# A change to a kernel

A Trainium2 kernel in raw Bass for eight cores. Each change is traced through the code before it is run; then its result is given, and at the end why.

## The inputs

From the reference program:

~~~python
D_MODEL = 1024
BATCH = 8
SEQ = 2048
DEPTH = 1
SSM_WIDTH = D_MODEL // 2
SSM_GROUP = 16
SSM_GROUPS = SSM_WIDTH // SSM_GROUP
SSM_STATE = 64
N_HEADS = 8
HEAD_DIM = 64
ATTN_WIDTH = N_HEADS * HEAD_DIM
KV_DIM = HEAD_DIM
IDX_HEADS = 4
IDX_DIM = 64
INDEX_TOPK = 256
Q_BLOCK = 128
N_BRANCH = 2
D_FF = -(-8 * D_MODEL // (3 * 256)) * 256
RMS_EPS = 1e-6
DT_MIN = 1e-3
DT_MAX = 1e-1
IN_SIZES = (SSM_WIDTH, ATTN_WIDTH, KV_DIM, KV_DIM, IDX_HEADS * IDX_DIM, IDX_DIM, IDX_HEADS, N_BRANCH * D_MODEL)
IN_COLS = sum(IN_SIZES)
IN_SPLITS = tuple(int(s) for s in np.cumsum(IN_SIZES)[:-1])
def setup_inputs(seed: int = 0) -> dict:
    key = jax.random.key(seed)
    ks = jax.random.split(key, 24)
    f32 = jnp.float32
    nrm = lambda k, shape, s: jax.random.normal(k, shape, f32) * s
    gain = lambda k, shape: 1.0 + 0.02 * jax.random.normal(k, shape, f32)
    Ld = DEPTH
    G, N, P = SSM_GROUPS, SSM_STATE, SSM_GROUP
    a_im = jnp.broadcast_to(math.pi * jnp.arange(N, dtype=f32), (Ld, G, N)) + 0.01 * jax.random.normal(ks[4], (Ld, G, N), f32)
    log_dt = jax.random.uniform(ks[5], (Ld, G), f32, math.log(DT_MIN), math.log(DT_MAX))
    return {
        "x": jax.random.normal(ks[0], (BATCH, SEQ, D_MODEL), f32),
        "norm1_g": gain(ks[1], (Ld, D_MODEL)),
        "w_in": nrm(ks[2], (Ld, D_MODEL, IN_COLS), D_MODEL ** -0.5),
        "A_re": -0.5 + 0.01 * jax.random.normal(ks[3], (Ld, G, N), f32),
        "A_im": a_im,
        "log_dt": log_dt,
        "B_re": nrm(ks[6], (Ld, G, N, P), (2 * P) ** -0.5),
        "B_im": nrm(ks[7], (Ld, G, N, P), (2 * P) ** -0.5),
        "C_re": nrm(ks[8], (Ld, G, P, N), (2 * N) ** -0.5),
        "C_im": nrm(ks[9], (Ld, G, P, N), (2 * N) ** -0.5),
        "D_skip": nrm(ks[10], (Ld, SSM_WIDTH), 1.0),
        "w_glu": nrm(ks[11], (Ld, SSM_WIDTH, SSM_WIDTH), SSM_WIDTH ** -0.5),
        "b_glu": nrm(ks[12], (Ld, SSM_WIDTH), 0.01),
        "q_norm_g": gain(ks[13], (Ld, HEAD_DIM)),
        "k_norm_g": gain(ks[14], (Ld, KV_DIM)),
        "idx_k_norm_g": gain(ks[15], (Ld, IDX_DIM)),
        "w_proj_ssm": nrm(ks[16], (Ld, SSM_WIDTH, D_MODEL), SSM_WIDTH ** -0.5),
        "w_proj_attn": nrm(ks[17], (Ld, ATTN_WIDTH, D_MODEL), ATTN_WIDTH ** -0.5),
        "w_out": nrm(ks[18], (Ld, D_MODEL, D_MODEL), D_MODEL ** -0.5),
        "norm2_g": gain(ks[19], (Ld, D_MODEL)),
        "w_ffn_gate": nrm(ks[20], (Ld, D_MODEL, D_FF), D_MODEL ** -0.5),
        "w_ffn_up": nrm(ks[21], (Ld, D_MODEL, D_FF), D_MODEL ** -0.5),
        "w_ffn_down": nrm(ks[22], (Ld, D_FF, D_MODEL), D_FF ** -0.5),
    }
~~~

## The kernel

This version passes the check below. Parts that the changes do not touch are left out, as marked.

~~~python
import math
import numpy as np
import concourse.bass as bass
import concourse.mybir as mybir
from concourse.bass_utils import run_bass_kernel_spmd
# ... lines 6 to 11 stand in the diff
L = 2048
D = 1024
NT = L // 128
DFF = 2816
NFC = DFF // 128
EPS = 1e-6
TM = 16
NM = L // TM
NS = 7
NEG = -30000.0
KSEL = 256
W_SCALE = (4 ** -0.5) * (64 ** -0.5)
class Region:
    def __init__(self, arena, start, end):
        self.arena, self.start, self.end, self.cur = arena, start, end, start
    def take(self, shape, dt):
        n = int(np.prod(shape[1:]))
        esz = 4 if dt in (F32, I32) else 2
        nb = (n * esz + 63) // 64 * 64
        off = self.cur
        self.cur += nb
        assert self.cur <= self.end, ("region overflow", shape, self.cur, self.end)
        v = self.arena[:, off // 2: off // 2 + (n * esz) // 2]
        if dt != BF16:
            v = v.bitcast(dt)
        if len(shape) == 3:
            v = v.rearrange("p (a b) -> p a b", a=shape[1])
        elif len(shape) == 4:
            v = v.rearrange("p (a b c) -> p a b c", a=shape[1], b=shape[2])
        elif len(shape) == 5:
            v = v.rearrange("p (a b c d) -> p a b c d", a=shape[1], b=shape[2], c=shape[3])
        if shape[0] < 128:
            v = v[0:shape[0]]
        return v
class Sig:
    def __init__(self, nc, name, plan):
        self.sem = nc.alloc_semaphore(name)
# ... lines 49 to 51 left out
    def up(self, key=None, n=1):
        self.n += n
        if key is not None:
            self.marks[key] = self.n
        return n
    def at(self, key):
        return self.plan[key] if self.plan is not None else 1
def build_pass(plans):
    nc = bass.Bass("TRN2", target_bir_lowering=False)
    sigs = {}
    def sig(name):
        s = Sig(nc, name, None if plans is None else plans[name])
        sigs[name] = s
        return s
    def din(name, shape):
        return nc.dram_tensor(name, list(shape), F32, kind="ExternalInput").ap()
# ... lines 68 to 92 left out
    arena = nc.alloc_sbuf_tensor("arena", [128, ARENA_BYTES // 2], BF16)
    psall = nc.alloc_psum_tensor("psall", [128, 8 * 512], F32)
    ps = [psall[:, i * 512:(i + 1) * 512] for i in range(8)]
# ... lines 96 to 102 left out
    RD_ = Region(arena, 102400, 130048)
# ... lines 104 to 114 left out
    yaT = ygT
# ... lines 116 to 121 left out
    wsg = RD_.take([128, NT, 4], F32)
    w_in_v = w_in.rearrange("(kc p) n -> p kc n", p=128)
    def tsl(tt):
        return slice(tt * 128, (tt + 1) * 128)
# ... lines 126 to 169 left out
    def phase_ab():
        S = Region(arena, OVER0, SCR1)
# ... lines 172 to 229 left out
        def act(e):
# ... lines 231 to 238 left out
            e.dma_start(out=AI, in_=A_im.rearrange("(st g2) n -> (g2 n) st", g2=2), allow_slow_non_contiguous=True).then_inc(lam_in.sem, 16)
            e.dma_start(out=AR, in_=A_re.rearrange("(st g2) n -> (g2 n) st", g2=2), allow_slow_non_contiguous=True).then_inc(lam_in.sem, 16)
# ... lines 241 to 247 left out
            for tt in range(NT):
# ... lines 249 to 251 left out
                e.activation(out=xnT[:, :, tsl(tt)], in_=psb(6 + tt % 2), func=AF.Copy).then_inc(xt.sem, xt.up(tt))
                if tt % 4 == 3:
                    for ct in range(4):
                        n = tt - 3 + ct
                        e.wait_ge(umm.sem, umm.at(n))
                        e.activation(out=uTp[:, ct, :, 32 * (tt // 4):32 * (tt // 4) + 32], in_=ps[2 + ct].rearrange("p (m j) -> p j m", j=16), func=AF.Copy).then_inc(uev.sem, uev.up(n))
# ... lines 258 to 260 left out
                if tt == 3:
                    e.wait_ge(ct_mm.sem, ct_mm.at("all"))
                    e.activation(out=CTr, in_=ps[0][:, 0:256].rearrange("p (s c) -> p s c", s=16), func=AF.Copy)
                    e.activation(out=CTi, in_=ps[0][:, 256:512].rearrange("p (s c) -> p s c", s=16), func=AF.Copy).then_inc(ac.sem, ac.up("ct"))
# ... lines 265 to 272 left out
        def chain(e):
# ... lines 274 to 285 left out
            e.tensor_tensor(out=EXK, in0=XD.unsqueeze(1).to_broadcast([128, 17, 16]), in1=IOK[:, 0:17].unsqueeze(2).to_broadcast([128, 17, 16]), op=ALU.mult).then_inc(ch.sem, ch.up())
# ... lines 287 to 363 left out
        def dve(e):
# ... lines 365 to 376 left out
            def norm(tt):
                b = tt % 3
                e.wait_ge(sqs.sem, sqs.at(tt))
                e.reciprocal(out=rs1[:, tt:tt + 1], in_=rt1[:, tt:tt + 1]).then_inc(rcp.sem, rcp.up(tt))
# ... lines 381 to 393 left out
        def pool(e):
# ... lines 395 to 404 left out
            e.tensor_copy(out=RHO, in_=RHO1.unsqueeze(2).to_broadcast([128, 16, 128])).then_inc(po.sem, po.up("rho"))
            e.wait_ge(po.sem, po.at("rho"))
            e.memset(RHO[:, :, 0:1], 0.0).then_inc(po.sem, po.up())
        def sp(e):
            e.dma_start(out=xbuf[0], in_=x[tsl(0), :]).then_inc(x_in[0].sem, 16)
            e.dma_start(out=g1b, in_=norm1_g.to_broadcast([128, D])).then_inc(g1_in.sem, 16)
            for tt in range(1, 4):
                e.dma_start(out=xbuf[tt], in_=x[tsl(tt), :]).then_inc(x_in[tt].sem, 16)
            for tt in range(4, NT):
                e.wait_ge(xn.sem, xn.at(tt - 4))
                e.dma_start(out=xbuf[tt % 4], in_=x[tsl(tt), :]).then_inc(x_in[tt % 4].sem, 16)
            for ct in range(4):
                e.wait_ge(uev.sem, uev.at(12 + ct))
                e.dma_start(out=scr_u[tsl(ct)], in_=uTp[:, ct]).then_inc(scr_w.sem, 16)
            e.wait_ge(scr_w.sem, 64)
            for k in range(16):
                i_ = 15 - k
                e.dma_start(out=U2[16 * (k % 8):16 * (k % 8) + 16, k // 8, :, :],
                            in_=bass.AP(scr_u.tensor, i_ * 128, [[2048, 16], [32768, 32], [1, 128]])).then_inc(u2_in.sem, 16)
# ... lines 424 to 429 left out
    def phase_s5():
# ... lines 431 to 447 left out
        di = sig("s5_di")
# ... lines 449 to 465 left out
        def pe(e):
# ... lines 467 to 472 left out
            for hf in range(2):
                e.wait_ge(w_ev.sem, w_ev.at(4 * hf + 3))
                for g in range(16):
                    pr, g2 = (16 * hf + g) // 2, g % 2
                    rows = slice(64 * g2, 64 * g2 + 64)
                    c0 = 2048 * hf + g2 * 1024 + (g // 2) * 128
# ... lines 479 to 482 left out
            for hf in range(2):
                e.wait_ge(k_ev.sem, k_ev.at(hf))
                for g in range(16):
                    pr, g2 = (16 * hf + g) // 2, g % 2
                    rows = slice(64 * g2, 64 * g2 + 64)
                    c0 = 2048 * hf + g2 * 1024 + (g // 2) * 128
# ... lines 489 to 505 left out
            for ct in range(4):
# ... lines 507 to 512 left out
                for g8 in range(8):
# ... lines 514 to 516 left out
                    for hj in range(2):
                        c0 = 2048 * (ct % 2) + g2 * 1024 + (g8 // 2) * 256 + hj * 128
# ... lines 519 to 539 left out
        def act(e):
            for blk in range(8):
                h, ri, ph = blk // 4, blk // 2 % 2, blk % 2
                e.wait_ge(w_tr.sem, w_tr.at(blk))
                e.activation(out=WT[:, h, ri, 8 * ph:8 * ph + 8, :], in_=psb(blk), func=AF.Copy).then_inc(w_ev.sem, w_ev.up(blk))
            for hf in range(2):
                e.wait_ge(m1_mm.sem, m1_mm.at(hf))
                e.activation(out=M01[:, 16 * hf:16 * hf + 16, :].rearrange("p (q g2) t -> p q g2 t", g2=2),
                             in_=psall[:, 2048 * hf:2048 * hf + 2048].rearrange("p (g2 q t) -> p q g2 t", g2=2, q=8), func=AF.Copy).then_inc(m1_ev.sem, m1_ev.up(hf))
            for ct in range(4):
                pv = psall[:, 2048 * (ct % 2):2048 * (ct % 2) + 2048]
# ... lines 551 to 553 left out
                e.activation(out=G1[ct % 2], in_=pv, func=AF.Square).then_inc(g_sq.sem, g_sq.up(ct))
                e.wait_ge(g_in.sem, g_in.at(ct))
                e.activation(out=G1[ct % 2], in_=G1[ct % 2], func=AF.Tanh, scale=GS * GC).then_inc(g_th.sem, g_th.up(ct))
            for oc in range(4):
                e.wait_ge(glu_mm.sem, glu_mm.at(oc))
                pv = psall[:, 2048 * (oc % 2):2048 * (oc % 2) + 2048].rearrange("p (j m) -> p m j", j=16)
                for c4 in range(4):
# ... lines 561 to 565 left out
                    e.activation(out=G1[0][:, csl(c4)].rearrange("p (m j) -> p m j", j=16), in_=pv[:, 32 * c4:32 * c4 + 32, :], func=AF.Tanh, scale=0.25, bias=bglu[:, oc:oc + 1]).then_inc(glu_sg.sem, glu_sg.up((oc, c4)))
        def dve(e):
            e.wait_ge(dp_in.sem, 32)
            e.tensor_scalar(out=bglu, in0=bglu, scalar1=0.5, scalar2=None, op0=ALU.mult).then_inc(bglu_ok.sem, bglu_ok.up("b"))
            e.tensor_tensor(out=DI, in0=ident_f[0:16, 0:16].unsqueeze(1).to_broadcast([16, 32, 16]), in1=Dp.unsqueeze(2).to_broadcast([16, 32, 16]), op=ALU.mult).then_inc(di.sem, di.up("di"))
            e.wait_ge(di.sem, di.at("di"))
            for hf in range(2):
# ... lines 573 to 577 left out
                e.tensor_tensor(out=krv[:, :, :, 0:16], in0=kv[:, :, :, 0:16], in1=DI[:, gs, :].rearrange("p (q g2) t -> p q g2 t", g2=2), op=ALU.add).then_inc(k_ev.sem, k_ev.up(hf))
            for hf in range(2):
                prs = slice(8 * hf, 8 * hf + 8)
                pv = psall[:, 2048 * hf:2048 * hf + 2048].rearrange("p (s r m) -> p s r m", s=8, r=2)
# ... lines 582 to 586 left out
                e.tensor_tensor(out=P1, in0=pv, in1=cn.unsqueeze(2).to_broadcast([128, 8, 2, 128]), op=ALU.mult).then_inc(sc.sem, sc.up())
                e.tensor_tensor(out=P2, in0=pv, in1=sn.unsqueeze(2).to_broadcast([128, 8, 2, 128]), op=ALU.mult).then_inc(sc.sem, sc.up(("rot", hf)))
                e.wait_ge(sc.sem, sc.at(("rot", hf)))
                e.tensor_tensor(out=ROT[:, 0], in0=P1[:, :, 0, :], in1=P2[:, :, 1, :], op=ALU.add).then_inc(sc.sem, sc.up())
                e.tensor_tensor(out=ROT[:, 1], in0=P1[:, :, 1, :], in1=P2[:, :, 0, :], op=ALU.subtract).then_inc(sc.sem, sc.up(("sum", hf)))
                e.wait_ge(sc.sem, sc.at(("sum", hf)))
                for ri in range(2):
                    e.tensor_tensor_scan(out=SCN[:, ri].rearrange("p s m -> p (s m)"), data0=RHO[:, prs, :].rearrange("p s m -> p (s m)"), data1=ROT[:, ri].rearrange("p s m -> p (s m)"), initial=0.0, op0=ALU.mult, op1=ALU.add).then_inc(sc.sem, sc.up(("scan", hf)))
                e.wait_ge(sc.sem, sc.at(("scan", hf)))
                e.tensor_tensor(out=P1v, in0=SCN, in1=cn.unsqueeze(1).to_broadcast([128, 2, 8, 128]), op=ALU.mult).then_inc(sc.sem, sc.up())
                e.tensor_tensor(out=P2v, in0=SCN, in1=sn.unsqueeze(1).to_broadcast([128, 2, 8, 128]), op=ALU.mult).then_inc(sc.sem, sc.up(("back", hf)))
                e.wait_ge(sc.sem, sc.at(("back", hf)))
# ... lines 599 to 601 left out
                e.tensor_tensor(out=Sbf[:, prs, 1, 1:129], in0=P1v[:, 1], in1=P2v[:, 0], op=ALU.add).then_inc(s_ok.sem, s_ok.up(hf))
            for ct in range(4):
                pv = psall[:, 2048 * (ct % 2):2048 * (ct % 2) + 2048]
                e.wait_ge(g_sq.sem, g_sq.at(ct))
                e.scalar_tensor_tensor(out=G1[ct % 2], in0=G1[ct % 2], scalar=1.0 / GC, in1=pv, op0=ALU.add, op1=ALU.mult).then_inc(g_in.sem, g_in.up(ct))
# ... lines 607 to 614 left out
            for n in range(16):
# ... lines 616 to 621 left out
                e.scalar_tensor_tensor(out=ysT[:, oc, csl(c4)].rearrange("p (m j) -> p m j", j=16), in0=G1[0][:, csl(n % 4)].rearrange("p (m j) -> p m j", j=16), scalar=1.0,
                                       in1=ygT[:, oc, :].rearrange("p (j m) -> p m j", j=16)[:, 32 * c4:32 * c4 + 32, :], op0=ALU.add, op1=ALU.mult).then_inc(glu_out.sem, glu_out.up(n))
        def pool(e):
            e.memset(Sbf[:, :, :, 0:1], 0.0).then_inc(z_ok.sem, z_ok.up("sbf"))
            e.memset(M00, 0.0).then_inc(z_ok.sem, z_ok.up("m00"))
            e.wait_ge(sc.sem, sc.at(("back", 1)))
# ... lines 628 to 633 left out
        def sp(e):
            e.wait_ge(z_ok.sem, z_ok.at("m00"))
            e.wait_ge(k_ev.sem, k_ev.at(1))
            for k8 in range(8):
                i8 = 7 - k8
                n = (8 - i8) * 16
                e.dma_start(out=M00[16 * k8:16 * k8 + 16, :, 16 * i8:128], in_=KR[:, :, 0:n]).then_inc(m0_in.sem, 16)
            for ct in range(4):
                e.wait_ge(g_out.sem, g_out.at(ct))
                e.dma_start(out=scr_y[:, :, 8 * ct:8 * ct + 8, :], in_=ygp[:, :, 8 * ct:8 * ct + 8, :]).then_inc(yscr[ct].sem, 16)
                e.wait_ge(yscr[ct].sem, 16)
                for g8 in range(5):
                    for hj in range(2):
                        y_back(e, yg_in, ct, g8, hj)
# ... lines 648 to 656 left out
    def phase_c():
        S = Region(arena, SCR0, SCR1)
# ... lines 659 to 688 left out
        def sp(e):
            e.dma_start(out=gqk, in_=q_norm_g.to_broadcast([128, 64])).then_inc(g_in.sem, 16)
            e.dma_start(out=gkb, in_=k_norm_g.to_broadcast([128, 64])).then_inc(g_in.sem, 16)
            e.dma_start(out=gib, in_=idx_k_norm_g.to_broadcast([128, 64])).then_inc(g_in.sem, 16)
# ... lines 693 to 733 left out
        def act(e):
            def stats(tt):
# ... lines 736 to 749 left out
                e.activation(out=wsg[:, tt, :], in_=ps[pk][:, 448:452], func=AF.Sign).then_inc(cpy.sem, cpy.up(tt))
            stats(0)
            for tt in range(NT):
# ... lines 753 to 755 left out
                e.activation(out=qT2[:, :, tsl(tt)], in_=psb(4 + 2 * (tt % 2))[:, 0:4, :], func=AF.Copy).then_inc(q_ev.sem, q_ev.up(tt))
        def dve(e):
# ... lines 758 to 760 left out
            def norm(tt):
# ... lines 762 to 764 left out
                e.tensor_reduce(out=ssq[:, tt, 0:8], in_=sq.rearrange("p (h d) -> p h d", h=8), axis=AX.X, op=ALU.add).then_inc(red.sem, red.up(tt))
                e.wait_ge(cpy.sem, cpy.at(tt))
                e.scalar_tensor_tensor(out=wab[:, tt, :], in0=ps[pk][:, 448:452], scalar=W_SCALE, in1=wsg[:, tt, :], op0=ALU.mult, op1=ALU.mult).then_inc(rcp.sem, rcp.up(("w", tt)))
                e.reciprocal(out=rsq[:, tt, :], in_=rtq[:, tt, :]).then_inc(rcp.sem, rcp.up(tt))
# ... lines 769 to 771 left out
                e.tensor_tensor(out=qh[b], in0=ps[pq].rearrange("p (h d) -> p h d", h=8),
                                in1=rsq[:, tt, 0:8].unsqueeze(2).to_broadcast([128, 8, 64]), op=ALU.mult).then_inc(nrm.sem, nrm.up(("q", tt)))
                e.scalar_tensor_tensor(out=kk[b][:, 0:2, :], in0=ps[pk][:, 0:64].unsqueeze(1).to_broadcast([128, 2, 64]), scalar=rsq[:, tt, 8:9], in1=gqk.unsqueeze(1).to_broadcast([128, 2, 64]), op0=ALU.mult, op1=ALU.mult)
                e.scalar_tensor_tensor(out=kk[b][:, 2:4, :], in0=ps[pk][:, 384:448].unsqueeze(1).to_broadcast([128, 2, 64]), scalar=rsq[:, tt, 9:10], in1=gib.unsqueeze(1).to_broadcast([128, 2, 64]), op0=ALU.mult, op1=ALU.mult)
                e.tensor_tensor(out=kk[b][:, 4:8, :], in0=ps[pk][:, 128:384].rearrange("p (h d) -> p h d", h=4),
                                in1=wab[:, tt, :].unsqueeze(2).to_broadcast([128, 4, 64]), op=ALU.mult).then_inc(nrm.sem, nrm.up(tt))
            norm(0)
            for tt in range(NT):
                if tt + 1 < NT:
                    norm(tt + 1)
                p5 = 5 + 2 * (tt % 2)
                e.wait_ge(k_tr.sem, k_tr.at(tt))
                e.tensor_copy(out=kT2[:, tsl(tt)], in_=psb(p5)[:, 0, :])
                e.tensor_copy(out=kiT2[:, tsl(tt)], in_=psb(p5)[:, 1, :])
                e.tensor_copy(out=qiT2[:, :, tsl(tt)], in_=psb(p5)[:, 2:4, :]).then_inc(k_ev.sem, k_ev.up(tt))
        with nc.Block() as block:
            block.tensor(pe)
            block.scalar(act)
            block.vector(dve)
            block.gpsimd(pool)
            block.sync(sp)
    def phase_attn():
        S = Region(arena, RD_.cur, SCR1)
        Q = Region(arena, RCm.start + 16384, RCm.end)
        NP = 7
# ... lines 797 to 829 stand in the diff
        ix_ad = sig("at_ix_ad")
        isc_ok = sig("at_isc")
        cd = sig("at_cnt_dve")
        ca = sig("at_cnt_act")
        up = sig("at_update")
        ps_ = sig("at_pool_step")
        tie = sig("at_tie")
        po = sig("at_pool")
        u_ok = sig("at_unsel")
# ... lines 839 to 845 stand in the diff
            todo = [(qt, c0, c1, hp) for qt in sorted(pair[k]) for c0, c1 in chunks(qt) for hp in range(2)]
            p = []
            for i, c in enumerate(todo):
                p.append([("idx",) + c] + ([("add",) + todo[i - 1]] if i else []))
            return p + [[("add",) + todo[-1]]]
        def attn_pieces(tiles):
            p = []
            for i, qt in enumerate(tiles):
                if i == 0:
                    p.append([("s", qt, 0)])
                for kt in range(qt + 1):
                    if kt < qt:
                        p.append([("s", qt, kt + 1), ("pv", qt, kt)])
                    elif i + 1 < len(tiles):
                        p.append([("s", tiles[i + 1], 0), ("pv", qt, kt)])
                    else:
                        p.append([("pv", qt, kt)])
# ... lines 863 to 889 stand in the diff
        o_prev = dict(zip(o_tiles[1:], o_tiles))
        for st in order:
            if st[0] == "idx":
                ix_seq[(st[1], st[2], st[4])] = len(ix_seq)
            elif st[0] == "s":
                s_seq[(st[1], st[2])] = len(s_seq)
        def psS(n):
            return psall[:, (2 + 2 * (n % 2)) * 512:(4 + 2 * (n % 2)) * 512]
        def pe(e):
            for st in order:
                if st[0] == "idx":
                    _, qt, c0, c1, hp = st
                    n = ix_seq[(qt, c0, hp)]
                    if n >= 1:
                        e.wait_ge(ix_re.sem, ix_re.at(n - 1))
                    e.matmul(ps[0][:, 0:c1 - c0], lhsT=qiT2[0:64, hp, tsl(qt)], rhs=kiT2[0:64, c0:c1], start=True, stop=True)
                    e.matmul(ps[1][:, 0:c1 - c0], lhsT=qiT2[64:128, hp, tsl(qt)], rhs=kiT2[64:128, c0:c1], start=True, stop=True).then_inc(ix_mm.sem, ix_mm.up(n))
                elif st[0] == "s":
                    _, qt, kt = st
                    n = s_seq[(qt, kt)]
                    if kt == 0:
                        if qt >= 2:
                            e.wait_ge(u_ok.sem, u_ok.at(qt))
# ... lines 913 to 915 left out
                    if qt >= 2:
                        msk = U[qt][:, tsl(kt)]
                    elif kt == qt:
                        msk = cmask
                    else:
                        msk = None
                    for half in range(2):
                        hr = slice(64 * half, 64 * half + 64)
                        i = e.matmul(o_[:, csl(half)], lhsT=kT2[hr, tsl(kt)], rhs=qT2[hr, :, tsl(qt)], start=True, stop=(msk is None))
                    if msk is not None:
                        for half in range(2):
                            i = e.matmul(o_[:, csl(half)], lhsT=msk, rhs=identN4, start=False, stop=True)
                    i.then_inc(s_mm.sem, s_mm.up(n))
                elif st[0] == "pv":
# ... lines 930 to 936 stand in the diff
        def act(e):
            e.wait_ge(k_ok.sem, k_ok.at("all"))
            for st in order:
                if st[0] == "idx":
                    _, qt, c0, c1, hp = st
# ... lines 942 to 958 stand in the diff
                        bias = cand[b][:, 1:2].bitcast(F32)
                    if ca.n >= 2:
                        e.wait_ge(ca.sem, ca.n - 1)
                    e.activation(out=junk_a[ca.n % 2][:, 0:width(qt)], in_=isc[qt], func=AF.Sign, bias=bias, accum_out=cnt[b][:, 1:2]).then_inc(ca.sem, ca.up((k, j)))
                elif st[0] == "s":
                    _, qt, kt = st
                    n = s_seq[(qt, kt)]
                    e.wait_ge(s_mm.sem, s_mm.at(n))
# ... lines 967 to 972 stand in the diff
            e.memset(TINY, 1.17549435e-38)
            e.memset(FLIP, -(1 << 31)).then_inc(k_ok.sem, k_ok.up("all"))
            e.wait_ge(k_ok.sem, k_ok.at("all"))
            def step(inst, s=ps_, key=None):
                inst.then_inc(s.sem, s.up(key))
                e.wait_ge(s.sem, s.n)
# ... lines 979 to 991 stand in the diff
                        e.wait_ge(ps_.sem, ps_.n)
                        step(e.tensor_scalar(out=sgn[b], in0=sgn[b], scalar1=1.0, scalar2=None, op0=ALU.add))
                        for g in range(2):
                            e.tensor_scalar(out=UPI[b][:, g, :], in0=POW[:, 0:31], scalar1=sgn[b][:, g:g + 1], scalar2=None, op0=ALU.mult).then_inc(ps_.sem, ps_.up())
                            e.tensor_scalar(out=DNF[b][:, g, :], in0=POW[:, 0:31], scalar1=sgn[b][:, g:g + 1], scalar2=-1.0, op0=ALU.mult, op1=ALU.mult).then_inc(ps_.sem, ps_.up())
                        e.wait_ge(ps_.sem, ps_.n)
                        e.tensor_tensor(out=cand[b][:, 0:1], in0=drop[b][:, 0:1], in1=UPI[b][:, 0, 30:31], op=ALU.add).then_inc(up.sem, up.up())
                        step(e.tensor_tensor(out=cand[b][:, 1:2], in0=drop[b][:, 1:2], in1=UPI[b][:, 1, 30:31], op=ALU.subtract), up, (k, 30))
                        step(e.tensor_tensor(out=candx[b], in0=cand[b], in1=UPI[b][:, :, 29], op=ALU.add))
                    else:
                        for g in range(2):
                            e.tensor_scalar(out=drop[b][:, g:g + 1], in0=cnt[b][:, g:g + 1], scalar1=off[g], scalar2=DNF[b][:, g, j:j + 1], op0=ALU.is_lt, op1=ALU.mult).then_inc(ps_.sem, ps_.up())
                        e.wait_ge(ps_.sem, ps_.n)
                        if j > 0:
                            step(e.tensor_tensor(out=cand[b], in0=candx[b], in1=drop[b], op=ALU.add), up, (k, j - 1))
                            if j > 1:
                                step(e.tensor_tensor(out=candx[b], in0=cand[b], in1=UPI[b][:, :, j - 2], op=ALU.add))
                        else:
# ... lines 1010 to 1016 stand in the diff
            e.wait_ge(k_ok.sem, k_ok.at("all"))
            def step(inst, s, key=None):
                inst.then_inc(s.sem, s.up(key))
                e.wait_ge(s.sem, s.n)
            for st in order:
                if st[0] == "add":
                    _, qt, c0, c1, hp = st
                    w = c1 - c0
                    n = ix_seq[(qt, c0, hp)]
                    e.wait_ge(ix_re.sem, ix_re.at(n))
# ... lines 1027 to 1041 stand in the diff
                            e.wait_ge(isc_ok.sem, isc_ok.at(pair[k][g]))
                        thr = 0.0
                    else:
                        e.wait_ge(up.sem, up.at((k, j)))
                        thr = cand[b][:, 0:1].bitcast(F32)
                    if cd.n >= 1:
                        e.wait_ge(cd.sem, cd.n)
# ... lines 1049 to 1055 stand in the diff
                    if k >= 2:
                        e.wait_ge(pv.sem, pv.at(s_seq[(pair[k - 2][g], pair[k - 2][g])]))
                    if g == 1:
                        step(e.tensor_scalar(out=Ti[b][:, 1:2], in0=Ti[b][:, 1:2], scalar1=FLIP, scalar2=None, op0=ALU.bitwise_xor), tie)
                        step(e.tensor_scalar(out=U[qt][:, 0:n], in0=isc[qt], scalar1=Ti[b][:, 1:2].bitcast(F32), scalar2=None, op0=ALU.is_gt, op1=ALU.add, accum_out=gtd[b][:, 0:1]), tie)
                        step(e.tensor_scalar(out=gtd[b][:, 1:2], in0=gtd[b][:, 0:1], scalar1=float(KSEL), scalar2=None, op0=ALU.is_ge), tie)
                        step(e.tensor_tensor(out=di[b][:, 1:2], in0=gtd[b][:, 1:2], in1=sgn[b][:, 1:2], op=ALU.mult), tie, ("d", k))
                        e.wait_ge(po.sem, po.at(k))
                        Tf = Ti[b][:, 1:2].bitcast(F32)
                        step(e.scalar_tensor_tensor(out=gtd[b][:, 0:1], in0=Tf, scalar=sgn[b][:, 1:2], in1=TINY, op0=ALU.mult, op1=ALU.is_ge), tie)
                        step(e.tensor_tensor(out=Tf, in0=Tf, in1=gtd[b][:, 0:1], op=ALU.mult), tie)
                    T = Ti[b][:, g:g + 1].bitcast(F32)
                    step(e.tensor_scalar(out=U[qt][:, 0:n], in0=isc[qt], scalar1=T, scalar2=None, op0=ALU.is_le, op1=ALU.add, accum_out=nn[b][:, g:g + 1]), tie)
                    step(e.tensor_scalar(out=rsel[b][:, g:g + 1], in0=nn[b][:, g:g + 1], scalar1=float(KSEL - n), scalar2=None, op0=ALU.add), tie)
                    for c0 in range(0, n, 1024):
                        c1 = min(n, c0 + 1024)
                        w = c1 - c0
                        step(e.tensor_scalar(out=E[:, 0:w], in0=isc[qt][:, c0:c1], scalar1=T, scalar2=None, op0=ALU.is_equal), tie)
                        step(e.tensor_tensor_scan(out=cum[:, 0:w], data0=E[:, 0:w], data1=E[:, 0:w], initial=0.0 if c0 == 0 else carry[b][:, g:g + 1], op0=ALU.add, op1=ALU.max), tie)
                        if c1 < n:
# ... lines 1076 to 1098 stand in the diff
        Wpa = S.take([128, 4, D], BF16)
        Wg1 = S.take([128, 8, D], BF16)
        Wg2 = S.take([128, 8, D], BF16)
        sg = [S.take([128, 512], F32) for _ in range(4)]
        mm = [S.take([128, 512], F32) for _ in range(4)]
        wpsv = w_proj_ssm.rearrange("(kc p) n -> p kc n", p=128)
        wpav = w_proj_attn.rearrange("(kc p) n -> p kc n", p=128)
        w_in_ok = [sig("m_w_in%d" % oc) for oc in range(8)]
        m_mm = sig("m_mm")
        m_sg = sig("m_sg")
        m_pr = sig("m_pr")
        m_out = sig("m_out")
        def pool(e):
            for oc in range(8):
                o = tsl(oc)
# ... lines 1114 to 1146 left out
        def dve(e):
            for n in range(32):
# ... lines 1149 to 1157 left out
                e.tensor_tensor(out=mergedT[:, oc, csl(tc)], in0=mm[s_], in1=mm[s_ + 1], op=ALU.add).then_inc(m_out.sem, m_out.up(n))
# ... lines 1159 to 1185 left out
    def phase_out():
        S = Region(arena, RA_.start, 139264)
# ... lines 1188 to 1208 left out
        def sp(e):
            e.dma_start(out=g2b, in_=norm2_g.to_broadcast([128, D])).then_inc(g2_in.sem, 16)
            e.dma_start(out=xbuf[0], in_=x[tsl(0), :]).then_inc(x_in[0].sem, 16)
            e.dma_start(out=xbuf[1], in_=x[tsl(1), :]).then_inc(x_in[1].sem, 16)
            for tt in range(NT):
                e.wait_ge(x1_ok.sem, x1_ok.at(tt))
                e.dma_start(out=x1d[tsl(tt), :], in_=x1[tt % 4]).then_inc(x1_out[tt % 4].sem, 16)
                if tt + 2 < NT:
                    e.dma_start(out=xbuf[tt % 2], in_=x[tsl(tt + 2), :]).then_inc(x_in[tt % 2].sem, 16)
            for b in range(4):
                e.wait_ge(x1_out[b].sem, 16 * (NT // 4))
# ... lines 1220 to 1241 left out
        def act(e):
# ... lines 1243 to 1248 left out
            for tt in range(NT):
# ... lines 1250 to 1252 left out
                e.activation(out=xn2T[:, :, tsl(tt)], in_=psb(6 + tt % 2), func=AF.Copy).then_inc(xt.sem, xt.up(tt))
        def dve(e):
            def resid(tt):
# ... lines 1256 to 1261 left out
                e.tensor_tensor(out=x1[tt % 4], in0=psall[:, b * 1024:(b + 1) * 1024], in1=xbuf[b], op=ALU.add).then_inc(x1_ok.sem, x1_ok.up(tt))
            e.wait_ge(g2_in.sem, 16)
            resid(0)
            for tt in range(NT):
# ... lines 1266 to 1269 left out
                e.reciprocal(out=rs2[:, tt:tt + 1], in_=rt2[:, tt:tt + 1]).then_inc(rcp.sem, rcp.up(tt))
# ... lines 1271 to 1280 left out
    def phase_ffn():
# ... lines 1282 to 1301 left out
        def pe(e):
            for half in range(2):
# ... lines 1304 to 1321 left out
                e.wait_ge(h_ok.sem, h_ok.at((half + 1) * NFC * 2 - 1))
                for nh in range(2):
                    e.wait_ge(wd_in[nh].sem, 16)
                    for t8 in range(8):
# ... lines 1326 to 1330 left out
                        i.then_inc(d_mm.sem, d_mm.up((half, nh, t8)))
# ... lines 1332 to 1337 left out
        def dve(e):
            for half in range(2):
# ... lines 1340 to 1346 left out
                for nh in range(2):
                    for t8 in range(8):
                        oi = half * 16 + nh * 8 + t8
                        e.wait_ge(d_mm.sem, d_mm.at((half, nh, t8)))
# ... lines 1351 to 1353 left out
                        e.tensor_tensor(out=obuf[oi % 3], in0=ps[4 + oi % 2], in1=x1b[oi % 4], op=ALU.add).then_inc(o_ok.sem, o_ok.up(oi))
        def sp(e):
            def load_x1(oi):
                half, nh, t8 = oi // 16, oi % 16 // 8, oi % 8
                e.dma_start(out=x1b[oi % 4], in_=x1d[tsl(half * 8 + t8), csl(nh)]).then_inc(x1_in[oi % 4].sem, 16)
            for oi in range(4):
                load_x1(oi)
            for oi in range(32):
                half, nh, t8 = oi // 16, oi % 16 // 8, oi % 8
                e.wait_ge(o_ok.sem, o_ok.at(oi))
                e.dma_start(out=y[tsl(half * 8 + t8), csl(nh)], in_=obuf[oi % 3]).then_inc(y_out[oi % 3].sem, 16)
                if oi + 4 < 32:
                    load_x1(oi + 4)
            e.wait_ge(y_out[0].sem, 16 * 11)
            e.wait_ge(y_out[1].sem, 16 * 11)
            e.wait_ge(y_out[2].sem, 16 * 10)
# ... lines 1370 to 1384 left out
    _, plans = build_pass(None)
    nc, _ = build_pass(plans)
# ... lines 1387 to 1409 left out
~~~

## The check

Each version is built for the chip and then run in the instruction-level simulator with its race detector on. The run must end, and the outputs must be finite and agree with the reference within bounds. A version can fail by a data race, a semaphore race, a deadlock, NaN or inf, wrong values, a read of memory that it has not written, or a refusal by the build. The simulator fills memory that was never written with NaN and refuses most reads of bytes that still belong to an earlier tile. The race detector takes semaphore waits and drains, with what follows from them, as order. Queue order serves between TensorE's matmuls and transposes, except in the row-tile case below; on another engine it does not order a compute instruction's write after an earlier compute instruction's read, whatever the distance. It also counts as data races, when nothing orders them, two engines on one PSUM bank and 32-partition quadrant, reads included; two matmuls from different row tiles of one tiling mode into one bank and quadrant; and two Pool instructions in which different Q7 cores both read or both write the same 16 partitions, the cores being counted from each operand's start partition. A wait on an engine's compute instruction covers its earlier compute instructions. Most reads of SBUF or PSUM bytes last written under another tensor's name are refused, padding included.

## Change 1, to the kernel above

~~~diff
--- before.py
+++ after.py
@@ -6,6 +6,8 @@
 F32 = mybir.dt.float32
 BF16 = mybir.dt.bfloat16
 I32 = mybir.dt.int32
+U8 = mybir.dt.uint8
+I8 = mybir.dt.int8
 AF = mybir.ActivationFunctionType
 ALU = mybir.AluOpType
 AX = mybir.AxisListType
@@ -797,33 +799,40 @@
         pair = [(2 * k + 2, 2 * k + 3) for k in range(NP)]
         def width(qt):
             return 128 * (qt + 1)
+        NF = 3
+        NRR = 2
         slot = []
-        for r in range(3):
-            ks = [k for k in range(NP) if k % 3 == r]
+        for r in range(NF + 1):
+            ks = [k for k in range(NP) if k % (NF + 1) == r]
             slot.append([S.take([128, max(width(pair[k][g]) for k in ks)], F32) for g in range(2)])
-        isc = {pair[k][g]: slot[k % 3][g][:, 0:width(pair[k][g])] for k in range(NP) for g in range(2)}
+        isc = {pair[k][g]: slot[k % (NF + 1)][g][:, 0:width(pair[k][g])] for k in range(NP) for g in range(2)}
         uslot = []
         for r in range(2):
             ks = [k for k in range(NP) if k % 2 == r]
             uslot.append([S.take([128, max(width(pair[k][g]) for k in ks)], BF16) for g in range(2)])
         U = {pair[k][g]: uslot[k % 2][g] for k in range(NP) for g in range(2)}
-        junk_d = S.take([128, width(14)], BF16)
-        junk_a = [S.take([128, width(15)], BF16) for _ in range(2)]
+        junk_d = S.take([128, max(width(p[0]) for p in pair) // 2], BF16).bitcast(U8)
+        junk_a = [S.take([128, max(width(p[1]) for p in pair) // 2], BF16).bitcast(I8) for _ in range(2)]
         E = Q.take([128, 1024], BF16)
         cum = Q.take([128, 1024], F32)
-        rr = [S.take([128, 2, 512], F32) for _ in range(3)]
+        rr = [S.take([128, 2, 512], F32) for _ in range(NRR)]
         PT = [Q.take([128, 1024], BF16) for _ in range(2)]
-        rden = Q.take([128, 512], F32)
+        osb = [Q.take([128, 512], F32) for _ in range(2)]
+        rbc = Q.take([128, 512], F32)
         POW = S.take([128, 32], F32)
         FLIP = S.take([128, 1], I32)
-        cnt, sgn, gtd = [[S.take([128, 2], F32) for _ in range(2)] for _ in range(3)]
-        cand, candx, drop, Ti, di = [[S.take([128, 2], I32) for _ in range(2)] for _ in range(5)]
-        UPI = [S.take([128, 2, 31], I32) for _ in range(2)]
-        DNF = [S.take([128, 2, 31], F32) for _ in range(2)]
-        nn = [S.take([128, 2], F32) for _ in range(2)]
-        rsel = [S.take([128, 2], F32) for _ in range(2)]
-        carry = [S.take([128, 2], F32) for _ in range(2)]
+        cnt, sgn, gtd = [[S.take([128, 2], F32) for _ in range(NF)] for _ in range(3)]
+        cand, candx, drop, Ti, di = [[S.take([128, 2], I32) for _ in range(NF)] for _ in range(5)]
+        UPI = [S.take([128, 2, 31], I32) for _ in range(NF)]
+        DNF = [S.take([128, 2, 31], F32) for _ in range(NF)]
+        nn = [S.take([128, 2], F32) for _ in range(NF)]
+        rsel = [S.take([128, 2], F32) for _ in range(NF)]
+        carry = [S.take([128, 2], F32) for _ in range(NF)]
+        dn = [S.take([128, 8], F32) for _ in range(2)]
+        rc = [S.take([128, 8], F32) for _ in range(2)]
         TINY = S.take([128, 1], F32)
+        den_d = nc.dram_tensor("den_scratch", [NT, 1024], F32).ap()
+        rec_d = nc.dram_tensor("rec_scratch", [NT, 1024], F32).ap()
         k_ok = sig("at_consts")
         ix_mm = sig("at_ix_mm")
         ix_re = sig("at_ix_re")
@@ -839,7 +848,13 @@
         s_mm = sig("at_s_mm")
         ex = sig("at_exp")
         pv = sig("at_pv")
-        oh_ok = sig("at_oh")
+        o_cp = sig("at_o_copy")
+        dn_out = sig("at_dn_out")
+        dn_in = sig("at_dn_in")
+        rc_ok = sig("at_rc")
+        rc_out = sig("at_rc_out")
+        rc_in = sig("at_rc_in")
+        ya_ok = sig("at_ya")
         def chunks(qt):
             return [(c0, min(width(qt), c0 + 512)) for c0 in range(0, width(qt), 512)]
         def idx_pieces(k):
@@ -863,27 +878,51 @@
                 p.append([("o", qt)])
             return p
         order = [s for p in idx_pieces(0) for s in p]
-        for w in range(NP + 1):
+        STAG = 11
+        late = []
+        slots = 0
+        def put(p):
+            for st in p:
+                if st[0] == "o":
+                    put_late(slots + 20)
+                order.append(st)
+                if st[0] == "o":
+                    late.append((slots + 4, ("or", st[1])))
+                    late.append((slots + 10, ("of", st[1])))
+        def put_late(now):
+            for item in sorted(late):
+                if item[0] <= now:
+                    order.append(item[1])
+                    late.remove(item)
+        for w in range(NP + NF - 1):
             back = []
             if w + 1 < NP:
                 back += idx_pieces(w + 1)
             if w == 0:
                 back += attn_pieces([0, 1])
-            if w >= 2:
-                back += attn_pieces(sorted(pair[w - 2]))
+            if 0 <= w - NF < NP:
+                back += attn_pieces(sorted(pair[w - NF]))
+            rounds = STAG if w < NP + NF - 2 else 32 - STAG * (NF - 1)
+            nslot = rounds * NF
             done = 0
-            for t in range(32):
-                k, j = ((w - 1, 15 - t // 2), (w, 31 - t // 2))[t % 2]
-                if 0 <= k < NP:
-                    order.append(("bit", k, j))
-                want = len(back) * (t + 1) // 32
+            for t in range(nslot):
+                k = w - NF + 1 + t % NF
+                i = t // NF + STAG * (w - k)
+                if 0 <= k < NP and i < 32:
+                    order.append(("bit", k, 31 - i))
+                    if i == 31:
+                        order += [("post", k, 0), ("post", k, 1)]
+                slots += 1
+                put_late(slots)
+                want = len(back) * (t + 1) // nslot
                 for p in back[done:want]:
-                    order += p
+                    put(p)
                 done = want
-            if w >= 1:
-                order += [("post", w - 1, 0), ("post", w - 1, 1)]
         for p in attn_pieces(sorted(pair[NP - 1])):
-            order += p
+            put(p)
+            slots += 1
+            put_late(slots)
+        put_late(slots + 20)
         ix_seq = {}
         s_seq = {}
         o_tiles = [st[1] for st in order if st[0] == "o"]
@@ -930,7 +969,7 @@
                     _, qt, kt = st
                     n = s_seq[(qt, kt)]
                     if kt == 0 and qt in o_prev:
-                        e.wait_ge(oh_ok.sem, oh_ok.at(o_prev[qt]))
+                        e.wait_ge(o_cp.sem, o_cp.at(o_prev[qt]))
                     e.wait_ge(ex.sem, ex.at(n))
                     e.matmul(ps[6], lhsT=vv[:, kt, 64:192], rhs=PT[n % 2][:, 0:512], start=(kt == 0), stop=(kt == qt))
                     e.matmul(ps[7], lhsT=vv[:, kt, 0:128], rhs=PT[n % 2][:, 512:1024], start=(kt == 0), stop=(kt == qt)).then_inc(pv.sem, pv.up(n))
@@ -942,17 +981,17 @@
                     w = c1 - c0
                     n = ix_seq[(qt, c0, hp)]
                     e.wait_ge(ix_mm.sem, ix_mm.at(n))
-                    if n >= 3:
-                        e.wait_ge(ix_ad.sem, ix_ad.at(n - 3))
-                    e.activation(out=rr[n % 3][:, :, 0:w], in_=psall[:, 0:1024].rearrange("p (h c) -> p h c", h=2)[:, :, 0:w], func=AF.Relu).then_inc(ix_re.sem, ix_re.up(n))
+                    if n >= NRR:
+                        e.wait_ge(ix_ad.sem, ix_ad.at(n - NRR))
+                    e.activation(out=rr[n % NRR][:, :, 0:w], in_=psall[:, 0:1024].rearrange("p (h c) -> p h c", h=2)[:, :, 0:w], func=AF.Relu).then_inc(ix_re.sem, ix_re.up(n))
                 elif st[0] == "bit":
                     _, k, j = st
-                    b = k % 2
+                    b = k % NF
                     qt = pair[k][1]
                     if j == 31:
                         e.wait_ge(isc_ok.sem, isc_ok.at(qt))
-                        if k >= 2:
-                            e.wait_ge(up.sem, up.at(("fin", k - 2)))
+                        if k >= NF:
+                            e.wait_ge(up.sem, up.at(("fin", k - NF)))
                         bias = 0.0
                     else:
                         e.wait_ge(up.sem, up.at((k, j)))
@@ -967,6 +1006,15 @@
                     if n >= 2:
                         e.wait_ge(pv.sem, pv.at(n - 2))
                     e.activation(out=PT[n % 2], in_=psS(n), func=AF.Exp, scale=0.125).then_inc(ex.sem, ex.up(n))
+                elif st[0] == "o":
+                    qt = st[1]
+                    e.wait_ge(pv.sem, pv.at(s_seq[(qt, qt)]))
+                    if qt in o_prev:
+                        e.wait_ge(ya_ok.sem, ya_ok.at(o_prev[qt]))
+                        e.wait_ge(dn_out.sem, 32 * o_tiles.index(qt))
+                    for half in range(2):
+                        i = e.activation(out=osb[half], in_=ps[6 + half], func=AF.Copy)
+                    i.then_inc(o_cp.sem, o_cp.up(qt))
         def pool(e):
             for j in range(31):
                 e.memset(POW[:, j:j + 1], float(1 << j))
@@ -979,13 +1027,13 @@
             for st in order:
                 if st[0] == "bit":
                     _, k, j = st
-                    b = k % 2
+                    b = k % NF
                     off = (float(KSEL), float(2 * KSEL - width(pair[k][1])))
                     e.wait_ge(cd.sem, cd.at((k, j)))
                     e.wait_ge(ca.sem, ca.at((k, j)))
                     if j == 31:
-                        if k >= 2:
-                            e.wait_ge(u_ok.sem, u_ok.at(pair[k - 2][1]))
+                        if k >= NF:
+                            e.wait_ge(u_ok.sem, u_ok.at(pair[k - NF][1]))
                         for g in range(2):
                             e.tensor_scalar(out=drop[b][:, g:g + 1], in0=cnt[b][:, g:g + 1], scalar1=off[g], scalar2=-1.0, op0=ALU.is_lt, op1=ALU.mult).then_inc(ps_.sem, ps_.up())
                             e.tensor_scalar(out=sgn[b][:, g:g + 1], in0=cnt[b][:, g:g + 1], scalar1=off[g], scalar2=-2.0, op0=ALU.is_lt, op1=ALU.mult).then_inc(ps_.sem, ps_.up())
@@ -1010,7 +1058,7 @@
                             step(e.tensor_tensor(out=Ti[b], in0=cand[b], in1=drop[b], op=ALU.add), up, ("fin", k))
                 elif st[0] == "post" and st[2] == 1:
                     k = st[1]
-                    b = k % 2
+                    b = k % NF
                     e.wait_ge(tie.sem, tie.at(("d", k)))
                     e.tensor_tensor(out=Ti[b][:, 1:2], in0=Ti[b][:, 1:2], in1=di[b][:, 1:2], op=ALU.add).then_inc(po.sem, po.up(k))
         def dve(e):
@@ -1027,15 +1075,15 @@
                     for h2 in range(2):
                         h = 2 * hp + h2
                         if h == 0:
-                            i = e.tensor_scalar(out=isc[qt][:, c0:c1], in0=rr[n % 3][:, h2, 0:w], scalar1=wsg[:, qt, 0:1], scalar2=None, op0=ALU.mult)
+                            i = e.tensor_scalar(out=isc[qt][:, c0:c1], in0=rr[n % NRR][:, h2, 0:w], scalar1=wsg[:, qt, 0:1], scalar2=None, op0=ALU.mult)
                         else:
-                            i = e.scalar_tensor_tensor(out=isc[qt][:, c0:c1], in0=rr[n % 3][:, h2, 0:w], scalar=wsg[:, qt, h:h + 1], in1=isc[qt][:, c0:c1], op0=ALU.mult, op1=ALU.add)
+                            i = e.scalar_tensor_tensor(out=isc[qt][:, c0:c1], in0=rr[n % NRR][:, h2, 0:w], scalar=wsg[:, qt, h:h + 1], in1=isc[qt][:, c0:c1], op0=ALU.mult, op1=ALU.add)
                         step(i, ix_ad, n if h2 == 1 else None)
                     if c1 == width(qt) and hp == 1:
                         e.tensor_tensor(out=isc[qt][:, tsl(qt)], in0=isc[qt][:, tsl(qt)], in1=cneg, op=ALU.add).then_inc(isc_ok.sem, isc_ok.up(qt))
                 elif st[0] == "bit":
                     _, k, j = st
-                    b = k % 2
+                    b = k % NF
                     qt = pair[k][0]
                     if j == 31:
                         for g in range(2):
@@ -1049,7 +1097,7 @@
                     e.tensor_scalar(out=junk_d[:, 0:width(qt)], in0=isc[qt], scalar1=thr, scalar2=None, op0=ALU.is_ge, op1=ALU.add, accum_out=cnt[b][:, 0:1]).then_inc(cd.sem, cd.up((k, j)))
                 elif st[0] == "post":
                     _, k, g = st
-                    b = k % 2
+                    b = k % NF
                     qt = pair[k][g]
                     n = width(qt)
                     e.wait_ge(up.sem, up.at(("fin", k)))
@@ -1076,23 +1124,44 @@
                             step(e.tensor_copy(out=carry[b][:, g:g + 1], in_=cum[:, w - 1:w]), tie)
                         step(e.scalar_tensor_tensor(out=E[:, 0:w], in0=cum[:, 0:w], scalar=rsel[b][:, g:g + 1], in1=E[:, 0:w], op0=ALU.is_le, op1=ALU.mult), tie)
                         step(e.tensor_tensor(out=U[qt][:, c0:c1], in0=U[qt][:, c0:c1], in1=E[:, 0:w], op=ALU.subtract), u_ok, qt)
-                elif st[0] == "o":
+                elif st[0] == "or":
                     qt = st[1]
-                    e.wait_ge(pv.sem, pv.at(s_seq[(qt, qt)]))
-                    if qt in o_prev:
-                        e.wait_ge(oh_ok.sem, oh_ok.at(o_prev[qt]))
-                    e.reciprocal(out=rden[0:64], in_=ps[6][64:128]).then_inc(oh_ok.sem, oh_ok.up())
-                    e.reciprocal(out=rden[64:128], in_=ps[7][0:64]).then_inc(oh_ok.sem, oh_ok.up(("r", qt)))
-                    e.wait_ge(oh_ok.sem, oh_ok.at(("r", qt)))
+                    m = o_tiles.index(qt)
+                    e.wait_ge(dn_in.sem, 16 * (m + 1))
+                    if m >= 2:
+                        e.wait_ge(rc_out.sem, 16 * (m - 1))
+                    e.reciprocal(out=rc[m % 2], in_=dn[m % 2]).then_inc(rc_ok.sem, rc_ok.up(qt))
+                elif st[0] == "of":
+                    qt = st[1]
+                    m = o_tiles.index(qt)
+                    e.wait_ge(rc_in.sem, 32 * (m + 1))
+                    e.wait_ge(o_cp.sem, o_cp.at(qt))
                     for half in range(2):
                         hr = slice(64 * half, 64 * half + 64)
-                        i = e.tensor_tensor(out=yaT[hr, :, tsl(qt)], in0=ps[6 + half][hr].rearrange("p (c q) -> p c q", c=4), in1=rden[hr].rearrange("p (c q) -> p c q", c=4), op=ALU.mult)
-                    i.then_inc(oh_ok.sem, oh_ok.up(qt))
+                        i = e.tensor_tensor(out=yaT[hr, :, tsl(qt)], in0=osb[half][hr].rearrange("p (c q) -> p c q", c=4), in1=rbc[hr].rearrange("p (c q) -> p c q", c=4), op=ALU.mult)
+                    i.then_inc(ya_ok.sem, ya_ok.up(qt))
+        def sp(e):
+            for m, qt in enumerate(o_tiles):
+                e.wait_ge(o_cp.sem, o_cp.at(qt))
+                e.dma_start(out=den_d[qt:qt + 1, 0:512], in_=osb[0][64:65, :]).then_inc(dn_out.sem, 16)
+                e.dma_start(out=den_d[qt:qt + 1, 512:1024], in_=osb[1][0:1, :]).then_inc(dn_out.sem, 16)
+                e.wait_ge(dn_out.sem, 32 * (m + 1))
+                if m >= 2:
+                    e.wait_ge(rc_ok.sem, rc_ok.at(o_tiles[m - 2]))
+                e.dma_start(out=dn[m % 2], in_=den_d[qt].rearrange("(p j) -> p j", j=8)).then_inc(dn_in.sem, 16)
+                e.wait_ge(rc_ok.sem, rc_ok.at(qt))
+                e.dma_start(out=rec_d[qt].rearrange("(p j) -> p j", j=8), in_=rc[m % 2]).then_inc(rc_out.sem, 16)
+                e.wait_ge(rc_out.sem, 16 * (m + 1))
+                if m >= 1:
+                    e.wait_ge(ya_ok.sem, ya_ok.at(o_tiles[m - 1]))
+                for half in range(2):
+                    e.dma_start(out=rbc[64 * half:64 * half + 64, :], in_=rec_d[qt:qt + 1, 512 * half:512 * half + 512].to_broadcast([64, 512])).then_inc(rc_in.sem, 16)
         with nc.Block() as block:
             block.tensor(pe)
             block.scalar(act)
             block.vector(dve)
             block.gpsimd(pool)
+            block.sync(sp)
     def phase_merge():
         S = Region(arena, RD_.start, SCR1)
         Wps = S.take([128, 4, D], BF16)
~~~

### Trace

1. The hunks in diff order.
 - Imports: adds `U8` and `I8`.
 - Buffers: `isc` gets `NF + 1` = 4 slots; `junk_d`/`junk_a` become 1-byte views; `rr` goes from 3 to 2; per-pair scalars go to 3 copies; `rden` is replaced by `osb`, `rbc`, `dn`, `rc`, plus DRAM `den_d`, `rec_d`.
 - Signals: `oh_ok` is replaced by seven.
 - `order`: three pairs interleaved with stagger 11, `post` after a pair's last bit, late `or`/`of` items.
 - PE `pv`: waits on `o_cp`.
 - ACT: `rr[n % NRR]`, `b = k % NF`, and a new `o` copying banks 6 and 7.
 - Pool: `b` and the reuse distance.
 - DVE: `rr` and `b`; `o` becomes `or` and `of`.
 - SP: new DMA chain.

2. Space. Q: `E` 2048, `cum` 4096, `PT` 4096, `osb` 4096, `rbc` 2048 make 16384 bytes, against 12288 before. The limit is `RCm.end`, whose line is left out. S: `isc` goes from (3968+2944+3456)·4 = 41472 to (2944+3456+3968+2432)·4 = 51200, +9728. Junk goes from 12032 to 1920+2·2048 = 6016, −6016. `rr` is −4096. The third scalar copies add 8·64 + 2·256 + 3·64 = 1216, and `dn`, `rc` add 256. The net is +1088. `RD_.cur` and `SCR1` are not printed, so neither total can be formed; a residual risk stays.

3. Junk dtypes. `take([128, 960], BF16).bitcast(U8)` gives 1920 elements, and pair 6's tile 14 needs `width(14)` = 1920. `junk_a` gives 2048, as `width(15)` needs. Values 0/1 fit uint8 and Sign's −1, 0, 1 fit int8. Counts go to `accum_out=cnt[b]...`, still F32; the Trainium skill describes the accumulator as adding fp32 results. The narrow-write rule concerns PSUM; these are SBUF. The operands are legal.

4. Does every pair get all 32 bits, in order? With `i = t // NF + STAG * (w - k)`, pair k has i 0..10 at w = k, 11..21 at w = k+1, and 22..31 at w = k+2 (i = 32 is dropped by `i < 32`). The last window is w = 8 with rounds 32 − 22 = 10; only k = 6 is valid and takes i 22..31. In w = 0 only t%3 = 2, k = 0 emits. Bits run j = 31..0 for each pair, with `post` directly after j = 0.

5. `isc` slot reuse. Window w emits `idx_pieces(w + 1)` into slot (w+1)%4, last held by pair w−3. That pair posted in window w−1. At w = 3, pair 4 writes slot 0, whose tenant 0 posted in window 2. DVE's post reads end in `step`, which waits. ACT's Sign reads are covered: Pool waits `ca.at((k, j))` before `("fin", k)`, and DVE waits fin in post. Three live pairs plus one being filled is exactly four.

6. `U` has two slots. Post of k in window k+2 waits on `pv.at(s_seq[(pair[k - 2][g], ...)])`; attention of pair k−2 is emitted in window k+1. For k = 2 that is windows 4 and 3. The wait names earlier work, so there is no cycle.

7. Per-pair scalars, b = k % 3. Pool's j = 31 for k = 3 waits `u_ok.at(pair[0][1])`, emitted in window 2 before window 3. That guards `sgn` and `Ti`. `cnt` column 0: DVE waited fin of k−3 inside its post. Column 1: ACT waits `up.at(("fin", k - NF))`. Interleaving changes no pair's handshake: Pool produces `(k, j - 1)` before DVE and ACT consume it. Between Pool's bit (k,0) and its post item, only DVE's post is needed, and DVE reaches it next.

8. `rr` with two buffers. ACT `idx` n waits `ix_ad.at(n - 2)`. Pieces give idx n−1, add n−2, idx n, so the add precedes it in list order. Within a pair and across pairs this closes.

9. Late items. `put` calls `put_late(slots + 20)` before each `o`. Pending entries are due at most 10 after the current slot at their insertion, so all flush. Sorting puts `or` (+4) before `of` (+10). The final flush empties the list. `slots` is read from the enclosing scope at call time, and `put_late` is defined before the first call.

10. PSUM banks 6 and 7. ACT `o` waits for the tile's last `pv`; PE's next tile waits `o_cp.at(o_prev[qt])` at kt = 0. The increment sits on ACT's second copy and covers the first. DVE no longer reads these banks. The removed `oh_ok` waits each have a replacement: PE uses `o_cp`, the wait between reciprocal and multiply becomes `rc_ok` and `rc_in`, and the output uses `ya_ok`.

11. Are the halves right? The old code read denominators from `ps[6][64:128]` and `ps[7][0:64]`. The new DMAs take `osb[0][64:65]` to columns 0..511 and `osb[1][0:1]` to 512..1023. `dn` views 1024 as 128×8, `rc` returns the same layout, and `rbc[0:64]` receives columns 0..511 while `rbc[64:128]` receives the rest. DVE multiplies `osb[half][hr]` by `rbc[hr]`, with both inputs starting in one quadrant. The 128 partitions of `rbc` are all written before the read.

12. DMA semaphores, m = 0, 1, 2. `dn_out`: two of 16, and SP waits 32(m+1) before reading `den_d`, so the DRAM read-after-write has its completion wait. `dn_in`: DVE waits 16(m+1); the next one is issued only after `rc_ok` of this tile, so no later increment can fill the count. `rc_out`: SP waits 16(m+1) before the broadcast. DVE's 16(m−1) at m = 2 asks for 16, which freed `rc[0]`; tile 1's increment was issued after SP saw 16. `rc_in`: DVE waits 32(m+1), and the next pair waits `ya_ok` of m, so no mixing. Full multiples are waited everywhere, as the Trainium skill's DMA page requires.

13. Reuse in that chain. `osb` is rewritten after `ya_ok` of the previous tile and `dn_out` 32m, covering the DVE and DMA readers. `rbc` is guarded by `ya_ok.at(o_tiles[m - 1])`. `dn[m % 2]` is guarded by `rc_ok` of m−2.

14. Could SP close a cycle? SP m needs o(m), or(m), of(m−1). or(m) needs only SP's first half; of(m) needs all of SP m. ACT o(m+1) needs of(m), placed before it on DVE. PE's next `pv` needs o(m), while ACT's exponential of the next tile's kt = 0 precedes o and depends only on the score matmul. Everything follows list order.

15. Smaller items. `block.sync(sp)` registers the queue. `den_d[qt]` splits 1024 as 128×8 with a contiguous inner run. The one-row broadcast has the shape form of `norm1_g.to_broadcast`. The reciprocal stays on DVE.

16. Weighing. No race, semaphore mix, cycle or wrong index was found. The riskiest new access is the rewrite of `osb` by ACT while DMAs and DVE may still read it; `e.wait_ge(dn_out.sem, 32 * o_tiles.index(qt))` together with the `ya_ok` wait closes it. What remains is space in the two unprinted regions, which would be a build refusal. The forecast is a pass.

Verdict before the run: it passes the check (chance of passing: 82 in 100).

### Result

The version passed the check. It also gave the right result on a Trainium2 chip.

## Why change 1 passed

A near version deadlocked:

~~~text
DeadlockException: Deadlock detected!
simulate(): machine quiescent with 5 timeline(s) still parked — deadlock:
  Core 0: ACT waits for DVE, DVE waits for ACT.
  Core 0: ACT is stuck at I-4820 (EventSemaphore, just before kernel.py:1014): at_ya (Sem203) is 4 and must be >= 5. DVE I-6426 (TensorTensor, kernel.py:1139) would add 1, but comes 12 instructions after I-6414, where DVE is stuck; 11 more instructions would add to it.
[cut]
~~~

From that version to this one:

~~~diff
--- before.py
+++ after.py
@@ -884,4 +884,6 @@
         def put(p):
             for st in p:
+                if st[0] == "o":
+                    put_late(slots + 20)
                 order.append(st)
                 if st[0] == "o":
~~~

The place that could most easily break is ACT's `("o", qt)` item. It blocks on `ya_ok.at(o_prev[qt])`, which DVE raises only at the previous tile's `("of", ...)` item, queued 10 slots after that tile's `o`. ACT and DVE both walk `order` in sequence, so no item whose ACT work DVE waits for on its way to `of` may stand between the next `o` and that `of`; it is enough that `of` stands in the list before the next `o`. `put_late(slots + 20)` ahead of each `o` ensures that.

The near version lacks those two lines, and its message shows `at_ya` at 4 with 5 needed: the sixth tile, 5, waiting for tile 4. In window 4 there are 31 pieces in 33 slots: `o` of tile 4 falls in slot 26, `o` of tile 5 in slot 33, so `of` of tile 4 is due at slot 36, in window 5. Window 5 has 35 pieces, so its second slot already holds an `add`. DVE would wait there on `ix_re` from ACT, which is parked at `o`. That `add` is the likely stop; the message does not name the wait. Tiles 2 and 3 have the same 7-slot gap, but window 4 places no `add` before that `of`, which fits the count of 4.

The rule comes from the code's list order and the message.

The trace in hindsight. One sentence of step 14 is too strong, without changing the forecast: ACT's exponential does not depend only on the score matmul, since it also waits `pv.at(n - 2)`, and it precedes the previous tile's `o` only inside a pair, because `attn_pieces` is called per pair and starts the next pair's first tile after that `o`. Neither wait names a later item in the list, so the step's conclusion stands. Steps 9 and 14 decide it: the flush puts every pending item out before the next `o`, and "ACT o(m+1) needs of(m), placed before it on DVE". Step 16 named the `osb` rewrite as the riskiest access and did not single out this ordering, though its closure holds. Step 2 rested on left-out lines for `RCm.end`, `RD_.cur` and `SCR1`. The passing build settles that both regions fit: S grew by 1088 bytes and Q rose from 12288 to 16384. The simulator pass also settles the race and semaphore doubts under its rules, and the reported chip run gave the right result.

To carry over. When work is deferred by a slot count in an order list that all engines share, check that each deferred item still stands before the first item whose wait needs it, at the closest spacing the list produces, including across a window boundary.
